# A change to a kernel

A Trainium2 kernel in raw Bass. Each change is traced through the code before it is run; then its result is given, and at the end why.

## The inputs

From the reference program:

~~~python
D_MODEL = 1024
BATCH = 1
SEQ = 512
DEPTH = 1
CONV_WIDTH = D_MODEL
CONV_KERNEL = 31
N_RET_HEADS = 8
RET_QK_DIM = D_MODEL // N_RET_HEADS
RET_V_DIM = 2 * RET_QK_DIM
RET_QK_WIDTH = N_RET_HEADS * RET_QK_DIM
RET_V_WIDTH = N_RET_HEADS * RET_V_DIM
RET_CHUNK = 128
ROPE_BASE = 10000.0
D_FF = 2816
FFN_CONV_KERNEL = 3
LN_EPS = 1e-5
DEEPNORM_ALPHA = (2.0 * DEPTH) ** 0.25
DEEPNORM_BETA = (8.0 * DEPTH) ** -0.25
N_MOD = 6
IN_SIZES = (RET_QK_WIDTH, RET_QK_WIDTH, RET_V_WIDTH, RET_V_WIDTH,
            CONV_WIDTH, CONV_WIDTH, D_MODEL, D_MODEL)
IN_WIDTH = sum(IN_SIZES)
IN_SPLITS = tuple(int(s) for s in np.cumsum(IN_SIZES)[:-1])
_first_inputs = first_inputs
_narrow_inputs = first_inputs
GRID_W = 64
CTX_LEN = 256
D_MIX = D_MODEL
HG_WIDTH = D_MIX // 2
HG_HEAD_DIM = 128
HG_HEADS = HG_WIDTH // HG_HEAD_DIM
ML_WIDTH = D_MIX - HG_WIDTH
ML_HEADS = 4
ML_V_DIM = ML_WIDTH // ML_HEADS
ML_QK_DIM = ML_V_DIM // 2
ML_QK_WIDTH = ML_HEADS * ML_QK_DIM
CONV_K = 3
def setup_inputs(seed=0):
    out = dict(first_inputs(seed))
    for name, value in second_inputs(seed + 1).items():
        if name != "x":
            out[name + "_2"] = value
    for name, value in third_inputs(seed + 2).items():
        if name != "x":
            out[name + "_3"] = value
    return out
def setup_inputs(seed=0):
    import zlib
    import numpy as np
    out = dict(_drawn_inputs(seed))
    spreads = {}
    factors = {'norm1_w_2': 3.003,
     'ml_conv_w_2': 7.916,
     'ml_conv_b_2': 115.197,
     'ml_norm_w_2': 5.507,
     'meta_tokens_3': 4.549,
     'attn_norm_g_3': 8.0,
     'mla_q_norm_g_3': 8.0,
     'w_uq_3': 3.714,
     'mla_kv_norm_g_3': 8.0,
     'ffn_norm_g_3': 8.0,
     'final_norm_g_3': 27.053}
    for name, (base, spread) in spreads.items():
        noise = np.random.default_rng([zlib.crc32(name.encode()), seed]).standard_normal(out[name].shape)
        drawn = base * np.exp(spread * noise) if base else spread * noise
        out[name] = jnp.asarray(drawn.astype(out[name].dtype))
    for name, factor in factors.items():
        out[name] = (out[name] * factor).astype(out[name].dtype)
    return out
~~~

## The kernel

This version passes the check below. Parts that the changes do not touch are left out, as marked.

~~~python
from contextlib import ExitStack
import numpy as np
import concourse.bass as bass
from concourse import mybir
F32 = mybir.dt.float32
F32R = mybir.dt.float32r
U8 = mybir.dt.uint8
I32 = mybir.dt.int32
ALU = mybir.AluOpType
ACT = mybir.ActivationFunctionType
AX = mybir.AxisListType
P = 128
D = 1024
DT = D // P
SEQ, CTX, META = 512, 256, 16
TOK = CTX + SEQ
LAT = CTX
FF = 2816
FT = FF // P
# ... lines 20 to 39 left out
RAW, PARTED = 3, 2
A_X = 0
A_XC = A_X + DT * SEQ
# ... lines 43 to 45 left out
A_S = A_LOW + PARTED * PIECE
ARENA = A_S + 32288
class Signal:
    def __init__(self, handle):
        self.sem, self.base = handle, 0
# ... lines 51 to 54 left out
class Arena:
    def __init__(self, below, above):
        self.below, self.above = below, above
# ... lines 58 to 62 left out
class Core:
    def __init__(self, nc, ctx, ap):
        self.nc, self.ap = nc, ap
        def sb(name, shape, dt=F32):
            return ctx.enter_context(nc.sbuf_tensor(name, shape, dt))
        def sig(name):
            self.signals.append(Signal(ctx.enter_context(nc.semaphore(name))))
            return self.signals[-1]
# ... lines 71 to 73 left out
        self.arena = Arena(sb("streams", [P, A_S]), sb("arena", [P, ARENA - A_S]))
# ... lines 75 to 77 left out
        self.vec = sb("vec", [P, NVEC])
        self.mod1 = sb("mod1", [P, 48])
        self.mod2 = sb("mod2", [P, 72, 2])
# ... lines 81 to 86 stand in the diff
        self.tri = sb("tri", [P, 2, P])
        self.rot32, self.rot96 = self.tri[:, 0, :], self.tri[:, 1, :]
        self.neg = sb("neg", [P, P])
        self.strip = sb("strip", [P, 4, P])
        self.sq = sb("sq", [P, 3, 512])
        self.rstd = sb("rstd", [P, 512])
        self.middle = self.rstd[:, 384:512]
# ... lines 94 to 99 stand in the diff
        self.X = self.a(A_X, DT, SEQ)
        self.XC = self.a(A_XC, DT, CTX)
        self.loaded = sig("loaded")
# ... lines 103 to 111 left out
        self.low_made = sig("low_made")
        self.piece_done = sig("piece_done")
        self.mod_done = sig("mod_done")
        self.bank_free = [sig(f"bank_free{b}") for b in range(8)]
        self.act_done = sig("act_done")
        self.dve_done = sig("dve_done")
        self.pe_done = sig("pe_done")
        self.parted = sig("parted")
        self.averaged = sig("averaged")
# ... lines 121 to 126 stand in the diff
        self.more = [sig(f"more{i}") for i in range(16)]
        self.bank_uses = [0] * 8
        self.bank_turn, self.bank_set = 0, range(8)
        self.pieces = []
# ... lines 131 to 136 left out
    def v(self, name, j=0, n=1):
        at = VEC_AT[name]
        return self.vec[:, at + j:at + j + n]
    def a(self, at, a, b):
        return self.arena[:, at:at + a * b].rearrange("p (a b) -> p a b", b=b)
    def as_terms(self, at, size):
        if (at, size) not in self.rounded:
            self.rounded[at, size] = self.nc.alloc_sbuf_tensor_at(f"terms_{at}_{size}", [P, size], F32R,
                                                                  offset=self.offset + 4 * at)
        return self.rounded[at, size]
    def r(self, at, a, b):
        return self.as_terms(at, a * b)[:, :].rearrange("p (a b) -> p a b", b=b)
    def take_bank(self):
        b = self.bank_set[self.bank_turn % len(self.bank_set)]
        self.bank_turn += 1
        self.bank_uses[b] += 1
        return b, self.bank_uses[b] - 1
# ... lines 154 to 156 left out
    def high(self, m):
        at = m % PARTED * PIECE
        return self.highs[:, at:at + self.pieces[self.dense_at[m]][1]]
    def low(self, m):
        at = m % PARTED * PIECE
        return self.lows[:, at:at + self.pieces[self.dense_at[m]][1]]
# ... lines 163 to 181 left out
    def make_high(self, act, m):
        if m >= len(self.dense_at):
            return
        n = self.dense_at[m]
        self.raw_there(act, n)
        if m >= PARTED:
            act.wait_ge(self.piece_done.sem, m - PARTED + 1)
        act.activation(self.high(m), self.raw(n), ACT.Copy).then_inc(self.high_made.sem, 1)
# ... lines 190 to 204 left out
    k.plan = {}
# ... lines 206 to 210 left out
    def dense(name, key=None, cuts=None, cols=P, tiles=None, mods=()):
        w = ap[name]
        tiles = tiles or range(w.shape[0])
        cuts = cuts or [(0, w.shape[2] // cols)]
        total, at = len(tiles) * len(cuts), 0
# ... lines 216 to 228 left out
        k.plan[key or name] = made
# ... lines 230 to 233 left out
    whole = [(0, 8), (8, 16), (16, 22)]
# ... lines 235 to 266 left out
    pieces, dense, counts = (), (), {}
    def sync(self, sp):
        pass
    def tensor(self, pe):
        pass
# ... lines 272 to 280 left out
class Modulation:
    def __init__(self, k, vector, out, junk):
        self.k, self.vector_of, self.out, self.junk = k, vector, out, junk
# ... lines 284 to 294 left out
    def before(self, dve, m):
        for q in self.k.rows_before[m] if m < len(self.k.rows_before) else ():
# ... lines 297 to 304 stand in the diff
        self.first, self.lead, self.last = first, None, None
        self.steps = len(self.tiles) // per
# ... lines 307 to 309 left out
        self.banks = [[k.take_bank() for _ in chunks] for _ in self.tiles]
# ... lines 311 to 317 left out
    def bank(self, n, c=0):
        a, b = self.chunks[c]
        return self.k.bank[self.banks[n][c][0]][:, :b - a]
    def free(self, n, c=0):
        return self.k.bank_free[self.banks[n][c][0]].sem, 1
    def evicted(self, eng, n, c=0):
        b, uses = self.banks[n][c]
        eng.wait_ge(self.k.bank_free[b].sem, uses + 1)
# ... lines 326 to 339 left out
    def tensor(self, pe):
        for i in range(self.steps):
            self.tensor_step(pe, i)
    def sweeps(self, pe):
        k, cols, norm, c = self.k, self.cols, self.paired, len(self.chunks) - 1
        pair = [(n, *self.tiles[n][0]) for n in range(2)]
        for n, m, _, _ in pair:
# ... lines 347 to 349 left out
        for n, m, _, kts in pair if c else ():
# ... lines 351 to 355 left out
        for n, m, _, kts in pair:
            pe.wait_ge(k.low_made.sem, m + 1)
            high, low = k.high(m), k.low(m)
# ... lines 359 to 364 left out
        for n, m, _, kts in pair:
# ... lines 366 to 370 left out
            mm.then_inc(k.piece_done.sem, 1)
    def three(self, pe, n, c, kk, kts):
        k, cols = self.k, self.cols
        m, _, _ = self.tiles[n][0]
        at, out = slice(kk * cols, (kk + 1) * cols), self.bank(n, c)
        x_high, x_low = self.src(kk, c)
        pe.matmul(out, k.high(m)[:, at], x_high, start=kk == 0, stop=False)
        pe.matmul(out, k.high(m)[:, at], x_low, start=False, stop=False)
        return pe.matmul(out, k.low(m)[:, at], x_high, start=False, stop=kk == kts - 1)
    def tensor_step(self, pe, i):
        k, cols = self.k, self.cols
# ... lines 382 to 388 stand in the diff
                    pe.wait_ge(k.bank_free[b].sem, uses)
            start, kts = self.tiles[n][0][1], self.tiles[n][-1][2]
            for m, a, b in self.tiles[n]:
                pe.wait_ge(k.low_made.sem, m + 1)
                high, low = k.high(m), k.low(m)
                for c in range(len(self.chunks)):
                    out = self.bank(n, c)
                    for kk in range(a, b):
                        if n == 0 and c == 0 and self.ready:
                            self.ready(pe, kk - start)
                        at = slice((kk - a) * cols, (kk - a + 1) * cols)
                        x_high, x_low = self.src(kk - start, c)
                        pe.matmul(out, high[:, at], x_high, start=kk == start, stop=False)
                        pe.matmul(out, high[:, at], x_low, start=False, stop=False)
                        mm = pe.matmul(out, low[:, at], x_high, start=False, stop=kk == kts - 1)
                mm.then_inc(k.piece_done.sem, 1)
    def some(self, pe, n, c, a, b, told=None):
        k, cols = self.k, self.cols
        m, _, kts = self.tiles[n][0]
        bank, uses = self.banks[n][c]
        if a == 0:
            if uses:
                pe.wait_ge(k.bank_free[bank].sem, uses)
            pe.wait_ge(k.low_made.sem, m + 1)
        high, low, out = k.high(m), k.low(m), self.bank(n, c)
        for kk in range(a, b):
            at = slice(kk * cols, (kk + 1) * cols)
            x_high, x_low = self.src(kk, c)
# ... lines 417 to 419 left out
        if b == kts:
            if c == len(self.chunks) - 1:
                mm.then_inc(k.piece_done.sem, 1)
# ... lines 423 to 427 left out
    def scalar_step(self, act, i):
        if self.lead:
            self.lead(act, i, self)
        for n in range(self.per * i, self.per * (i + 1)):
# ... lines 432 to 437 stand in the diff
    def vector(self, dve):
# ... lines 439 to 451 left out
class TokenDense(Dense):
    def __init__(self, k, name, src, rows, act, row=None, **rest):
        super().__init__(k, name, src, [(0, 512)] * len(rows), 1, act, **rest)
        self.rows, self.row = rows, row
    def bank(self, n, t=0):
        return self.k.bank[self.banks[n][t][0]][:self.rows[t], :]
    def tensor_step(self, pe, i):
        k = self.k
        for b, uses in self.banks[i]:
# ... lines 461 to 479 left out
def run(k, passes):
# ... lines 481 to 508 left out
    for p in in_turn():
# ... lines 510 to 516 stand in the diff
            squared = lambda j: early[j % len(early)]
        self.squared, self.slots = squared or (lambda j: k.sq[:, j % 3, :n]), nt if squared else 3
        self.gain, self.post, self.shift, self.parts, self.after = gain, post, shift, parts, after
# ... lines 520 to 523 left out
        self.sum_bank = k.take_bank()
        self.shifts = bool(post or shift)
# ... lines 526 to 537 stand in the diff
        w = self.strip
        for g in range(4):
# ... lines 540 to 542 left out
    def widen(self, pe, of, x):
        w = self.strip
        for g in range(4):
# ... lines 546 to 551 stand in the diff
        self.sums(pe)
        self.widened(pe)
    def bank_there(self, pe, of):
        if of[1]:
            pe.wait_ge(self.k.bank_free[of[0]].sem, of[1])
    def means_of(self, pe):
        k, nt = self.k, self.nt
# ... lines 559 to 568 left out
    def sums(self, pe):
        k, nt = self.k, self.nt
        self.bank_there(pe, self.sum_bank)
        for j in range(nt):
            if self.early:
                pe.wait_ge(*k.squared_early(j + 1))
            else:
                pe.wait_ge(*k.act_done(j + 1))
            self.by_strips(pe, self.sum_bank, self.squared(j), j == 0, j == nt - 1).then_inc(k.pe_done.sem, 1)
    def widened(self, pe):
        k = self.k
        pe.wait_ge(*k.inverted(1))
        self.widen(pe, self.sum_bank, k.rstd[:, :self.strip]).then_inc(k.widened.sem, 1)
    def scalar(self, act):
        if self.center:
# ... lines 584 to 589 stand in the diff
        act.wait_ge(*k.pe_done(1))
        if k.spread.base:
# ... lines 592 to 594 left out
    def early_square(self, act, j):
        k = self.k
        self.after(act, j)
        if j >= len(self.early):
            act.wait_ge(*k.pe_done(j - len(self.early) + 1))
        act.activation(self.squared(j), self.src(j), ACT.Square).then_inc(k.squared_early.sem, 1)
    def squares(self, act):
# ... lines 602 to 620 left out
    def shifted(self, act):
# ... lines 622 to 624 left out
        for j in range(self.nt):
            act.wait_ge(*k.dve_done(self.centred + 1 + j))
            bias = self.shift(j) if self.shift else 0.0
# ... lines 628 to 631 left out
            if self.parts:
                if self.post:
                    act.wait_ge(*k.act_done(done))
# ... lines 635 to 640 stand in the diff
        dve.wait_ge(*k.act_done((0 if self.early else self.nt) + self.act_each * (j + 1)))
        if self.shift and not self.post:
            ins = dve.scalar_tensor_tensor(low, self.whole(j), self.shift(j), high, ALU.add, ALU.subtract)
        else:
            ins = dve.tensor_tensor(low, self.whole(j), high, ALU.subtract)
        ins.then_inc(k.parted.sem, 1)
    def centring(self, dve):
        k = self.k
        dve.wait_ge(*k.spread(1))
        for j in range(self.nt):
            dve.tensor_tensor(self.whole(j), self.src(j), self.bank(self.mean_bank), ALU.subtract
                              ).then_inc(k.dve_done.sem, 1)
        dve.wait_ge(*k.dve_done(self.nt))
        dve.sem_inc(k.bank_free[self.mean_bank[0]].sem, 1)
    def inverse(self, dve):
        k, w = self.k, self.strip
        dve.wait_ge(*k.rooted(1))
        dve.reciprocal(k.rstd[:, :w], k.rstd[:, :w]).then_inc(k.inverted.sem, 1)
    def scaling(self, dve):
        k, nt = self.k, self.nt
        rstd = self.bank(self.sum_bank)
        dve.wait_ge(*k.widened(1))
        for j in range(nt):
            x = self.whole(j) if self.center else self.src(j)
            if self.gain:
                ins = dve.scalar_tensor_tensor(self.whole(j), x, self.gain(j), rstd, ALU.mult, ALU.mult)
            else:
                ins = dve.tensor_tensor(self.whole(j), x, rstd, ALU.mult)
            ins.then_inc(k.dve_done.sem, 1)
# ... lines 670 to 675 stand in the diff
                self.lows(dve, j)
    def vector(self, dve):
        if self.center:
# ... lines 679 to 681 left out
    def high_ready(self, eng, j):
        eng.wait_ge(*self.k.act_done(self.act_each * (j + 1 - self.nt)))
    def ready(self, eng, j):
        if self.parts:
            eng.wait_ge(*self.k.parted(j + 1 - self.nt))
        elif self.shifts:
# ... lines 688 to 693 stand in the diff
        self.squares_at = k.a(A_XC, heads, 512)
        self.banks = [k.take_bank() for _ in range(heads)]
        n = heads
        self.counts = {k.act_done: n, k.pe_done: n, k.rooted: n, k.inverted: n, k.widened: n, k.dve_done: 2 * n}
    def sums(self, pe):
        k = self.k
        for h, (b, uses) in enumerate(self.banks):
            if uses:
                pe.wait_ge(k.bank_free[b].sem, uses)
            pe.wait_ge(*k.act_done(h + 1))
            for g in range(4):
                mm = pe.matmul(k.bank[b][32 * g:32 * g + 32, :P], k.mean[:, 2, 0:32],
                               self.squares_at[:, h, g * P:(g + 1) * P], start=True, stop=True)
            mm.then_inc(k.pe_done.sem, 1)
    def widened(self, pe):
        k = self.k
        for h, (b, _) in enumerate(self.banks):
            pe.wait_ge(*k.inverted(h + 1))
            for g in range(4):
                mm = pe.matmul(k.bank[b][:, g * P:(g + 1) * P], k.strip[:, g, :], k.rstd[:, h * P:(h + 1) * P],
                               start=True, stop=True)
            mm.then_inc(k.widened.sem, 1)
    def squares(self, act):
# ... lines 717 to 722 left out
        for h, (b, _) in enumerate(self.banks):
# ... lines 724 to 740 left out
        for h, (b, _) in enumerate(self.banks):
# ... lines 742 to 745 left out
        for h, (b, _) in enumerate(self.banks):
            dve.wait_ge(*k.dve_done(self.heads + h + 1))
            dve.sem_inc(k.bank_free[b].sem, 1)
    def tensor(self, pe):
        self.sums(pe)
        self.widened(pe)
# ... lines 752 to 761 left out
    def __init__(self, k, src, parts, nt, after=None):
        self.k, self.src, self.parts, self.nt, self.after = k, src, parts, nt, after
        self.counts = {k.act_done: nt, k.parted: nt}
# ... lines 765 to 778 left out
        self.k, self.dense, self.norm, self.at = k, dense, norm, at
        self.counts = {s: dense.counts.get(s, 0) + norm.counts.get(s, 0) for s in (*dense.counts, *norm.counts)}
# ... lines 781 to 803 left out
    def tensor(self, pe):
        self.woven(pe, self.steps_of["pe"], self.dense.tensor_step)
# ... lines 806 to 827 left out
LAT_ONLY = [(0, SEQ)]
class Start(Pass):
    def __init__(self, k):
        self.k = k
        self.counts = {k.loaded: 16 * 8, k.x_loaded: 32, k.c_loaded: 16, k.c_made: 1, k.constants: 9}
# ... lines 833 to 839 left out
        tiles = slice(n * half, n * half + n)
# ... lines 841 to 875 left out
    def __init__(self, k, whole, gain, shift, parts):
        super().__init__(k, lambda j: k.X[:, j, :], whole, DT, SEQ, 0, LN_EPS, True, gain, None, shift, parts)
        self.counts[k.gained] = 2
    def sync(self, sp):
        self.k.fetch_to(sp, self.k.dense_at[PARTED - 1])
    def tensor(self, pe):
        pe.wait_ge(*self.k.x_loaded(0))
        pe.wait_ge(*self.k.constants(0))
        super().tensor(pe)
# ... lines 885 to 920 left out
    def __init__(self, k):
        self.k, self.taken = k, 0
# ... lines 923 to 960 left out
def to_tiles(k, name, src, chunks, func, dst, bias=None, ready=None, beside=None, paired=None):
# ... lines 962 to 966 left out
    return Dense(k, name, src, chunks, 1, act_evict, ready=ready, beside=beside, paired=paired)
class RowParts(Pass):
    def __init__(self, k):
        self.k, self.counts = k, {k.act_done: 1, k.constants: 3}
# ... lines 971 to 994 left out
    sums = value_sums(k)
# ... lines 996 to 1006 left out
    def __init__(self, k, done):
        self.k, self.done, self.counts = k, done, {k.loaded: 16}
# ... lines 1009 to 1073 left out
        self.counts = {self.swapped: n, self.folded: 4 * n, self.roped: 2 * n, self.scored: 4 * n,
                       self.weighted: 4 * n, self.summed: n, self.squared: 2 * n, self.copied: n, self.varied: n,
                       self.rooted: n, self.inverted: n, self.widened: n, self.normed: n, self.tabled: 16 * n}
        self.qk = k.a(B1_QK, 16, 512)
        self.decay = k.a(B1_DECAY, 2, 512)
        self.at = [0, 512, 896, 1152]
# ... lines 1080 to 1083 left out
        at = self.at[j]
# ... lines 1085 to 1088 left out
        bank, col = self.where[j]
# ... lines 1090 to 1213 left out
    def __init__(self, k, retention):
        self.k, self.retention, self.counts = k, retention, {k.c_loaded: 32, k.c_made: 2}
# ... lines 1216 to 1228 left out
    def __init__(self, k, down):
        self.k, self.down, self.counts = k, down, {k.c_loaded: 16, k.c_made: 1}
# ... lines 1231 to 1242 left out
    def __init__(self, k):
        self.k, self.counts = k, {k.gained: 2}
# ... lines 1245 to 1252 left out
    r, low, high = k.a(B1_QK, 16, 512), k.r(B1_QK, 16, 512), k.r(B1_V, 16, 512)
# ... lines 1254 to 1257 left out
    def lows(dve, i):
        dve.wait_ge(*k.act_done(i + 1))
        dve.tensor_tensor(low[:, i, :], r[:, i, :], high[:, i, :], ALU.subtract).then_inc(k.parted.sem, 1)
# ... lines 1261 to 1277 left out
def retention_out(k):
    gate = k.a(B1_GB, DT, 512)
    r_high, r_low = k.r(B1_V, 16, 512), k.r(B1_QK, 16, 512)
    high, low = k.r(B1_HIGH, DT, 512), k.r(B1_LOW, DT, 512)
    def act_evict(act, i, d):
        act.wait_ge(*k.dve_done(i + 1))
        act.activation(high[:, i, :], k.X[:, i, :], ACT.Copy).then_inc(k.act_done.sem, 1)
    def lows(dve, i):
        dve.wait_ge(*k.act_done(i + 1))
        dve.tensor_tensor(low[:, i, :], k.X[:, i, :], high[:, i, :], ALU.subtract).then_inc(k.parted.sem, 1)
    def dve_evict(dve, i, d):
# ... lines 1289 to 1298 left out
def residual(k, name, src, chunks, gate, alpha=1.0, ready=None, reloaded=False, x=None, squares=None):
# ... lines 1300 to 1302 left out
    def act_evict(act, i, d):
        if i == 0:
            if reloaded:
                act.wait_ge(*k.x_loaded(0))
# ... lines 1307 to 1330 stand in the diff
    return made
def behind(k, dense_squares, norm):
    dense_squares.append(norm)
    return norm
# ... lines 1335 to 1340 stand in the diff
    def scalar(self, act):
        k = self.k
        act.wait_ge(*k.parted(0))
        act.dma_start(k.X, k.ap["x_t"].rearrange("(k p) t -> p k t", p=P)).then_inc(k.x_loaded.sem, 16)
def conv_up(k, src, parts, norm):
    y = k.stage
    def lows(dve, i):
        dve.wait_ge(*k.act_done(4 * i + 4))
        dve.tensor_tensor(parts(i)[1], y[:, i % 2, 0, :512], parts(i)[0], ALU.subtract).then_inc(k.parted.sem, 1)
    def act_evict(act, i, d):
        if i >= 2:
            act.wait_ge(*k.parted(i - 1))
        for g in range(2):
            d.done(act, 2 * i + g)
            act.activation(y[:, i % 2, g, :512], d.bank(2 * i + g), ACT.Identity, bias=k.v("ffn_b", 2 * i + g),
                           scale=k.v("ffn_w", 6 * i + 3 * g + 2)).then_inc(k.act_done.sem, 1)
# ... lines 1357 to 1360 left out
    def dve_evict(dve, i, d):
# ... lines 1362 to 1366 left out
        for g in range(2):
            dve.wait_ge(*k.dve_done(3 * i + g + 1))
            out = y[:, i % 2, g, 2:512]
            dve.scalar_tensor_tensor(out, d.bank(2 * i + g)[:, :510], k.v("ffn_w", 6 * i + 3 * g), out,
                                     ALU.mult, ALU.add).then_inc(*d.free(2 * i + g))
# ... lines 1372 to 1375 left out
        dve.tensor_tensor(y[:, i % 2, 0, :512], y[:, i % 2, 0, :512], y[:, i % 2, 1, :512], ALU.mult
                          ).then_inc(k.dve_done.sem, 1)
        if i == FT - 1:
# ... lines 1379 to 1385 stand in the diff
    def whole(i):
        return k.stage[:, i % 2, :, :].rearrange("p a b -> p (a b)")
    def lows(dve, i):
        dve.wait_ge(*k.act_done(i + 1))
        dve.tensor_tensor(parts(i)[1], whole(i)[:, :total], parts(i)[0], ALU.subtract).then_inc(k.parted.sem, 1)
# ... lines 1391 to 1396 stand in the diff
        for c in range(nch):
# ... lines 1398 to 1403 stand in the diff
            d.evicted(dve, 2 * i, c)
            dve.tensor_tensor(s, s, d.bank(2 * i + 1, c), ALU.mult).then_inc(*d.free(2 * i + 1, c))
        if i:
# ... lines 1407 to 1413 stand in the diff
    def sync(self, sp):
# ... lines 1415 to 1417 left out
def terms(k, high_at, low_at, n, width):
    high, low = k.r(high_at, n, width), k.r(low_at, n, width)
    return lambda j: (high[:, j, :], low[:, j, :])
def block_one(k):
# ... lines 1422 to 1435 left out
    whole = k.a(B1_V, DT, SEQ)
# ... lines 1437 to 1476 left out
    centred = k.a(B1_HIDDEN, DT, SEQ)
    second = Norm(k, lambda j: k.X[:, j, :], lambda j: centred[:, j, :], DT, SEQ, 0, LN_EPS, True,
                  lambda j: k.gain[:, 1, j:j + 1], None, lambda j: k.mod1[:, 24 + j:25 + j], h, ln1.ready)
    hidden = terms(k, B1_HIDDEN, B1_HIDDEN + FT * SEQ, FT, SEQ)
    up = conv_up(k, h_src, hidden, second)
# ... lines 1482 to 1509 left out
ML_RUN = A_XC
# ... lines 1511 to 1520 left out
LAST_HIDDEN = A_S + 8192
BOTH = [(0, CTX), (CTX, TOK)]
class SecondGains(Pass):
    def __init__(self, k, rows, a, b, gains, gates):
        self.k, self.rows, self.a, self.b, self.gains, self.gates = k, rows, a, b, gains, gates
        self.counts = {k.gained: 2}
# ... lines 1527 to 1532 left out
        for at, w in self.gains:
            ins = dve.scalar_tensor_tensor(k.gain[:, at, :], k.mod2[:, 24 * (at // 2) + 8:24 * (at // 2) + 16, w], 1.0,
                                           k.v(f"norm{at // 2 + 1}", 0, 8), ALU.add, ALU.mult)
        for at, t, w in self.gates:
# ... lines 1537 to 1554 left out
    both = [k.arena[:, A_XC + 2 * TOK:A_XC + 2 * TOK + 512], k.arena[:, B2_WORK + 3 * TOK:B2_WORK + 3 * TOK + 512]]
# ... lines 1556 to 1560 left out
    gated, ready, scored, merged, turned, turn_copied, kv_done, states, summed, taken, placed = k.more[0:11]
# ... lines 1562 to 1582 left out
    def bank(n, lev):
        return B[(8 * n + lev) % 3]
# ... lines 1585 to 1773 left out
        self.tiles = [(d, i) for d in (self.of_keys, self.of_queries, self.of_gates) for i in range(d.steps)]
# ... lines 1775 to 1780 left out
    def low(self, gp, n):
        d, i = self.tiles[n]
        d.gpsimd_step(gp, i)
# ... lines 1784 to 1792 left out
        at = ML_QX + 512 * t if t < 2 else ML_X + 512 * (t - 2)
# ... lines 1794 to 1809 left out
    def there(self, eng):
        for t in range(2):
            for c in range(2):
                self.of_keys.evicted(eng, t, c)
# ... lines 1814 to 1842 left out
        at = ML_DIAG + P * (9 * t + tap)
# ... lines 1844 to 1851 left out
        bank, uses = self.banks[t]
# ... lines 1853 to 1861 left out
        bank, _ = self.banks[t]
# ... lines 1863 to 1867 left out
    def __init__(self, k, gates, heads, chain, inputs):
        self.k, self.gates, self.heads, self.chain, self.inputs = k, gates, heads, chain, inputs
        self.counts = dict(heads.counts)
        self.counts.update({chain.smoothed: 3, chain.folded: 2, chain.scanned: 10, k.loaded: 16,
                            inputs.tapped: 24, inputs.weights_made: 2, inputs.queries_in: 2})
        inputs.banks = [k.take_bank() for _ in range(2)]
# ... lines 1874 to 1880 left out
    def tensor(self, pe):
        self.heads.sums(pe)
        self.gates.tensor(pe)
        self.heads.widened(pe)
        for t in range(2):
            self.inputs.smoothed(pe, t)
# ... lines 1887 to 1911 left out
    sums = k.arena[:, ML_RUN:ML_RUN + 2 * TOK].rearrange("p (d t) -> p d t", t=TOK)
# ... lines 1913 to 1915 left out
    def __init__(self, k):
        self.k = k
        self.raw, self.sums, self.top = gate_rows(k)
        self.soft = k.a(ML_SOFT, 2, TOK)
        self.ones = k.arena[:, ML_ONES:ML_ONES + TOK]
        self.smoothed, self.folded, self.scanned = k.more[0:3]
# ... lines 1922 to 1934 left out
        act.activation(soft, soft, ACT.Exp, scale=-1.0).then_inc(self.smoothed.sem, 1)
        act.wait_ge(*self.smoothed(2))
        act.activation(soft, soft, ACT.Ln, bias=1.0).then_inc(self.smoothed.sem, 1)
# ... lines 1938 to 1951 left out
        ones, sums, top, scanned = self.ones, self.sums, self.top, self.scanned
# ... lines 1953 to 1985 left out
    spread, negated, clipped, weighed, scored, probed, summed, saved, bounded, inverted, widened, finished, placed = \
# ... lines 1987 to 2181 left out
    meta, whole = k.a(A_XC, DT, META), k.a(A_XC + 256, DT, META)
    high, low = k.r(B3_HIGH, DT, META + SEQ), k.r(B3_LOW, DT, META + SEQ)
# ... lines 2184 to 2187 left out
    def __init__(self, k):
        self.k, self.counts = k, {k.loaded: 16, k.c_loaded: 64}
# ... lines 2190 to 2203 left out
def block_two(k, before, down_one):
# ... lines 2205 to 2249 left out
    passes.append(to_tiles(k, "w_f2", src, BOTH, ACT.Copy, lambda i, c: fpre[:, i, slice(*BOTH[c])],
                           ready=lambda pe, kk: pe.wait_ge(*k.parted(kk + 1 - DT))))
# ... lines 2252 to 2263 left out
    hidden = terms(k, LAST_HIDDEN, LAST_HIDDEN + FT * SEQ, FT, SEQ)
    first = Halves(k, lambda j: outs[j], h, HEADS2)
    heads = HeadNorms(k, k.a(ML_OUT, HEADS2, 512), "ml_norm", k.a(ML_O, HEADS2, 512), HEADS2)
    halves = Halves(k, lambda j: outs[HEADS2 + j], lambda j: h(HEADS2 + j), HEADS2, heads.ready)
# ... lines 2268 to 2277 stand in the diff
    slots = [k.arena[:, A_XC + 512 * j:A_XC + 512 * (j + 1)] for j in (1, 2, 3)] + [k.sq[:, j, :] for j in (1, 2, 0)]
    slots += [k.arena[:, at:at + 512] for at in (ARENA - 1040, ARENA - 528)]
# ... lines 2280 to 2289 left out
KEYS = [(0, META)] + [(a, a + P) for a in QUERY]
# ... lines 2291 to 2345 left out
    def bias(self, b):
        at = A3_BIAS + BIAS_AT[b]
        return self.k.arena[:, at:at + WIDTH[b]]
# ... lines 2349 to 2432 left out
        def there(tile, c=0):
            dense, i = self.tiles[tile]
            return lambda eng, j: dense.evicted(eng, i + j, c)
# ... lines 2436 to 2745 left out
    def __init__(self, k):
        self.k, self.counts = k, {k.loaded: 32}
# ... lines 2748 to 2751 left out
    def tensor(self, pe):
        pe.wait_ge(*self.k.loaded(32))
class Over(Pass):
    def __init__(self, mixing):
        self.mixing = mixing
    def tensor(self, pe):
        self.mixing.over(pe)
def block_three(k, before):
# ... lines 2760 to 2780 left out
    def pair(h):
# ... lines 2782 to 2797 left out
    normed = k.a(LAST_HIDDEN, DT, SEQ)
    hidden = terms(k, LAST_HIDDEN, LAST_HIDDEN + FT * SEQ, FT, SEQ)
# ... lines 2800 to 2809 stand in the diff
    return [halves, mixed, middle, up, down, final]
class Store(Pass):
    def __init__(self, k, last, out):
        self.k, self.last, self.out = k, last, out
    def sync(self, sp):
        k = self.k
        rows = self.out.rearrange("(k p) t -> p k t", p=P)
        for j in range(DT):
            self.last.ready(sp, j)
            sp.dma_start(rows[:, j, :], k.X[:, j, :]).then_inc(k.stored.sem, 16)
# ... lines 2820 to 3004 left out
~~~

## The check

Each version is built for the chip and then run in the instruction-level simulator with its race detector on. The run must end, and the outputs must be finite and agree with the reference within bounds. A version can fail by a data race, a semaphore race, a deadlock, NaN or inf, wrong values, a read of memory that it has not written, or a refusal by the build. The simulator fills memory that was never written with NaN and refuses most reads of bytes that still belong to an earlier tile.

## Change 1, to the kernel above

~~~diff
--- before.py
+++ after.py
@@ -81,6 +81,7 @@
         self.gain = sb("gain", [P, 8, DT])
         self.eps = sb("eps", [P, 2])
         self.unused = sb("unused", [P, 1])
+        self.bent = sb("bent", [P, 4])
         self.ident = sb("ident", [P, P])
         self.rot = sb("rot", [P, P])
         self.masks = sb("masks", [P, 16, P], U8)
@@ -94,6 +95,7 @@
         at = nc.sbuf_base
         self.stage = sb("stage", [P, 2, 2, 516])
         self.stage_r = nc.alloc_sbuf_tensor_at("stage_r", [P, 2064], F32R, offset=at)
+        self.shift_r = self.as_terms(ARENA - 1056, 2 * DT)[:, :].rearrange("p (a b) -> p a b", b=2)
         self.row, self.row_r = self.arena.above[:, ARENA - A_S - 2048:], self.as_terms(ARENA - 2048, 2048)
         self.highs, self.lows = self.as_terms(A_HIGH, PARTED * PIECE), self.as_terms(A_LOW, PARTED * PIECE)
         self.bank = [ctx.enter_context(nc.psum_tensor(f"bank{i}", [P, 512], F32)) for i in range(8)]
@@ -121,6 +123,14 @@
         self.spread = sig("spread")
         self.rooted = sig("rooted")
         self.squared_early = sig("squared_early")
+        self.ahead_high = sig("ahead_high")
+        self.ahead_low = sig("ahead_low")
+        self.roots_kept = sig("roots_kept")
+        self.shift_high = sig("shift_high")
+        self.shift_parted = sig("shift_parted")
+        self.shift_summed = sig("shift_summed")
+        self.ahead_gated = sig("ahead_gated")
+        self.ahead_made = sig("ahead_made")
         self.inverted = sig("inverted")
         self.widened = sig("widened")
         self.stored = sig("stored")
@@ -297,8 +307,10 @@
             self.row(dve, q)
 class Dense(Pass):
     def __init__(self, k, name, src, chunks, per=1, act=None, dve=None, counts=None, ready=None, first=None,
-                 beside=None, paired=None):
-        self.beside, self.paired = beside, paired
+                 beside=None, paired=None, ahead=None):
+        self.beside, self.paired, self.ahead = beside, paired, ahead
+        if ahead:
+            ahead.dense = self
         self.k, self.src, self.chunks, self.per = k, src, chunks, per
         self.tiles = k.plan[name]
         self.act_evict, self.dve_evict, self.counts, self.ready = act, dve, counts or {}, ready
@@ -382,7 +394,7 @@
         if self.paired and i == 0:
             self.sweeps(pe)
         for n in range(self.per * i, self.per * (i + 1)):
-            if self.paired and n < 2:
+            if self.paired and n < 2 or self.ahead and n < self.ahead.tiles:
                 continue
             for b, uses in self.banks[n]:
                 if uses:
@@ -432,6 +444,8 @@
             for m, _, _ in self.tiles[n]:
                 if self.last and m == self.tiles[-1][-1][0]:
                     self.last(act)
+                if self.ahead and m + PARTED in self.ahead.after_tile.values():
+                    continue
                 self.k.make_high(act, m + PARTED)
         if self.act_evict:
             self.act_evict(act, i, self)
@@ -510,7 +524,7 @@
         pass
 class Norm(Pass):
     def __init__(self, k, src, whole, nt, n, mean, eps, center, gain=None, post=None, shift=None, parts=None,
-                 after=None, squared=None, early=None):
+                 after=None, squared=None, early=None, ahead=None):
         self.k, self.src, self.whole, self.nt, self.n, self.center = k, src, whole, nt, n, center
         self.early, self.lows_last = early, False
         if early:
@@ -526,12 +540,15 @@
         self.means = 1 if center else 0
         self.centred = nt if center else 0
         self.act_each = (1 if post or not parts else 0) + (1 if parts else 0) if self.shifts or parts else 0
+        self.ahead = ahead
         self.counts = {k.pe_done: self.means + nt, k.act_done: nt + nt * self.act_each,
                        k.dve_done: self.centred + nt, k.parted: nt if parts else 0,
                        k.rooted: 1, k.inverted: 1, k.widened: 1, k.averaged: self.means, k.spread: self.means}
         if early:
             self.counts[k.squared_early] = nt
             self.counts[k.act_done] -= nt
+        if ahead:
+            self.counts.update(ahead.counts)
     def bank(self, of):
         return self.k.bank[of[0]][:, :self.n]
     def by_strips(self, pe, of, x, start, stop):
@@ -546,6 +563,9 @@
             mm = pe.matmul(self.k.bank[of[0]][:, g * w:(g + 1) * w], self.k.strip[:, g, :], x, start=True, stop=True)
         return mm
     def tensor(self, pe):
+        if self.ahead:
+            self.ahead.tensor(pe, self)
+            return
         if self.center:
             self.means_of(pe)
             self.means_widened(pe)
@@ -584,6 +604,8 @@
             self.averages(act)
         self.squares(act)
         self.root(act)
+        if self.ahead:
+            self.ahead.keep_roots(act, self)
         self.shifted(act)
     def averages(self, act):
         k = self.k
@@ -635,6 +657,8 @@
                 act.activation(self.parts(j)[0], self.whole(j), ACT.Identity, bias=0.0 if self.post else bias
                                ).then_inc(k.act_done.sem, 1)
                 done += 1
+            if self.ahead:
+                self.ahead.next_high(act, j)
     def lows(self, dve, j):
         k = self.k
         high, low = self.parts(j)
@@ -670,6 +694,8 @@
             if self.parts and j >= 1 and not self.lows_last:
                 self.lows(dve, j - 1)
         dve.wait_ge(*k.dve_done(self.centred + nt))
+        if self.ahead:
+            dve.wait_ge(*k.roots_kept(1))
         dve.sem_inc(k.bank_free[self.sum_bank[0]].sem, 1)
         if self.parts:
             for j in range(0 if self.lows_last else nt - 1, nt):
@@ -688,6 +714,98 @@
             eng.wait_ge(*self.k.act_done(j + 1 - self.nt))
         else:
             eng.wait_ge(*self.k.dve_done(j + 1 - self.nt))
+class Ahead:
+    def __init__(self, k, name, x, gain, parts, tiles, shift=None):
+        self.k, self.x, self.gain, self.parts, self.shift = k, x, gain, parts, shift
+        self.tiles, self.dense = tiles, None
+        self.pieces = [t[0][0] for t in k.plan[name][:tiles + PARTED]]
+        self.after_tile = dict(zip((1, 4, 7), self.pieces[PARTED:2 * tiles - 1 if tiles > 2 else 2 * PARTED]))
+        self.counts = {k.ahead_high: DT, k.ahead_low: DT, k.roots_kept: 1}
+        if shift:
+            self.shift_bank = k.take_bank()
+            self.counts.update({k.shift_high: 1, k.shift_parted: 1, k.shift_summed: tiles})
+    def high(self, act, j):
+        act.activation(self.parts(j)[0], self.x(j), ACT.Identity, scale=self.gain(j)).then_inc(self.k.ahead_high.sem, 1)
+    def low(self, dve, j):
+        k = self.k
+        dve.wait_ge(*k.ahead_high(j + 1))
+        high, low = self.parts(j)
+        dve.scalar_tensor_tensor(low, self.x(j), self.gain(j), high, ALU.mult, ALU.subtract).then_inc(k.ahead_low.sem, 1)
+    def shift_highs(self, act):
+        if self.shift:
+            act.activation(self.k.shift_r[:, :, 0], self.shift, ACT.Copy).then_inc(self.k.shift_high.sem, 1)
+    def shift_lows(self, dve):
+        k = self.k
+        if self.shift:
+            dve.wait_ge(*k.shift_high(1))
+            dve.tensor_tensor(k.shift_r[:, :, 1], self.shift, k.shift_r[:, :, 0], ALU.subtract
+                              ).then_inc(k.shift_parted.sem, 1)
+    def some(self, pe, n, a, b):
+        k, d = self.k, self.dense
+        m, c = self.pieces[n], len(d.chunks) - 1
+        high, low, out = k.high(m), k.low(m), d.bank(n, c)
+        if a == 0:
+            bank, uses = d.banks[n][c]
+            if uses:
+                pe.wait_ge(k.bank_free[bank].sem, uses)
+            pe.wait_ge(k.low_made.sem, m + 1)
+        for kk in range(a, b):
+            if n == 0:
+                pe.wait_ge(*k.ahead_low(kk + 1))
+            x_high, x_low = self.parts(kk)
+            at = slice(kk * P, (kk + 1) * P)
+            pe.matmul(out, high[:, at], x_high, start=kk == 0, stop=False)
+            pe.matmul(out, high[:, at], x_low, start=False, stop=False)
+            mm = pe.matmul(out, low[:, at], x_high, start=False, stop=kk == DT - 1)
+        if b < DT:
+            return
+        if self.shift:
+            bank, uses = self.shift_bank
+            if n == 0:
+                pe.wait_ge(*k.shift_parted(1))
+                if uses:
+                    pe.wait_ge(k.bank_free[bank].sem, uses)
+            out = k.bank[bank][:, 2 * n:2 * n + 2]
+            for kk in range(DT):
+                at = slice(kk * P, (kk + 1) * P)
+                pe.matmul(out, high[:, at], k.shift_r[:, kk, :], start=kk == 0, stop=False)
+                mm = pe.matmul(out, low[:, at], k.shift_r[:, kk, :], start=False, stop=kk == DT - 1)
+        mm.then_inc(k.piece_done.sem, 1)
+    def tensor(self, pe, norm):
+        self.some(pe, 0, 0, 2)
+        norm.sums(pe)
+        self.some(pe, 0, 2, 5)
+        norm.widened(pe)
+        self.some(pe, 0, 5, DT)
+        for n in range(1, self.tiles):
+            self.some(pe, n, 0, DT)
+    def keep_roots(self, act, norm):
+        k = self.k
+        act.wait_ge(*k.widened(1))
+        act.activation(k.rstd[:, :], norm.bank(norm.sum_bank), ACT.Copy).then_inc(k.roots_kept.sem, 1)
+    def next_high(self, act, j):
+        if j in self.after_tile:
+            self.k.make_high(act, self.after_tile[j])
+    def there(self, eng, n):
+        eng.wait_ge(self.k.piece_done.sem, self.pieces[n] + 1)
+    def scaled(self, dve, n, out):
+        self.there(dve, n)
+        dve.tensor_tensor(out, self.dense.bank(n, len(self.dense.chunks) - 1), self.k.rstd[:, :], ALU.mult
+                          ).then_inc(*self.dense.free(n, len(self.dense.chunks) - 1))
+    def sum_shift(self, dve, n):
+        k = self.k
+        if self.shift:
+            self.there(dve, n)
+            dve.tensor_reduce(k.bent[:, n:n + 1], k.bank[self.shift_bank[0]][:, 2 * n:2 * n + 2], AX.X, ALU.add
+                              ).then_inc(k.shift_summed.sem, 1)
+            if n == self.tiles - 1:
+                dve.wait_ge(*k.shift_summed(self.tiles))
+                dve.sem_inc(k.bank_free[self.shift_bank[0]].sem, 1)
+    def bias(self, eng, n):
+        if not self.shift:
+            return 0.0
+        eng.wait_ge(*self.k.shift_summed(n + 1 - self.tiles))
+        return self.k.bent[:, n:n + 1]
 class HeadNorms(Pass):
     def __init__(self, k, out, weight, gate, heads):
         self.k, self.out, self.weight, self.gate, self.heads = k, out, weight, gate, heads
@@ -1307,24 +1425,38 @@
             for n in range(DT):
                 act.activation(tile(n, 0), tile(n, 0), ACT.Copy, scale=alpha).then_inc(k.act_done.sem, 1)
     def act_square(act, i, d):
+        ahead = squares[0].ahead
         if i:
             squares[0].early_square(act, i - 1)
+            if ahead:
+                ahead.high(act, i - 1)
+        elif ahead:
+            ahead.shift_highs(act)
         if i == DT - 1:
             k.roots_next(act)
     def act_last(act):
         squares[0].early_square(act, DT - 1)
+        if squares[0].ahead:
+            squares[0].ahead.high(act, DT - 1)
     def act_roots(act, i, d):
         if alpha != 1.0:
             act_evict(act, i, d)
         if i == DT - 2 and squares is None:
             k.roots_next(act)
     def dve_evict(dve, i, d):
+        ahead = squares[0].ahead if squares else None
+        if ahead and i:
+            ahead.low(dve, i - 1)
+        elif ahead:
+            ahead.shift_lows(dve)
         d.done(dve, i)
         if alpha != 1.0:
             dve.wait_ge(*k.act_done(i + 1))
         for c in reversed(range(nch)):
             dve.scalar_tensor_tensor(tile(i, c), d.bank(i, c), gate(i, c) if gate else 1.0, tile(i, c),
                                      ALU.mult, ALU.add).then_inc(*d.free(i, c))
+        if ahead and i == DT - 1:
+            ahead.low(dve, i)
     made = Dense(k, name, src, chunks, 1, act_roots, dve_evict, {k.act_done: DT} if alpha != 1.0 else None, ready)
     if squares is not None:
         made.lead, made.last = act_square, act_last
@@ -1335,6 +1467,11 @@
 def staged_slots(k):
     staged = k.stage[:, :, :, :].rearrange("p a b c -> p (a b c)")
     return [staged[:, 512 * j:512 * (j + 1)] for j in range(4)] + [k.sq[:, j, :] for j in (1, 2, 0)]
+def last_hidden(k, gain, name, shift=None):
+    high = k.r(LAST_HIDDEN + (FT - DT) * SEQ, DT, SEQ)
+    low = k.r(LAST_HIDDEN + (2 * FT - DT) * SEQ, DT, SEQ)
+    slots = staged_slots(k) + [k.arena[:, LAST_HIDDEN + DT * SEQ:LAST_HIDDEN + (DT + 1) * SEQ]]
+    return Ahead(k, name, lambda j: k.X[:, j, :], gain, lambda j: (high[:, j, :], low[:, j, :]), 4, shift), slots
 class Reload(Pass):
     def __init__(self, k):
         self.k, self.counts = k, {k.x_loaded: 16}
@@ -1379,7 +1516,7 @@
             lows(dve, i)
     return Dense(k, "w_up", src, LAT_ONLY, 2, act_evict, dve_evict,
                  {k.act_done: 4 * FT, k.dve_done: 3 * FT, k.parted: FT}, paired=norm)
-def swiglu(k, name, src, chunks, parts, n, norm):
+def swiglu(k, name, src, chunks, parts, n, norm, ahead=None):
     widths = [b - a for a, b in chunks]
     at = [sum(widths[:c]) for c in range(len(chunks))]
     nch, total = len(chunks), sum(widths)
@@ -1391,6 +1528,13 @@
     def act_evict(act, i, d):
         if i >= 2:
             act.wait_ge(*k.parted(i - 1))
+        if ahead and 2 * i < ahead.tiles:
+            s = whole(i)[:, :total]
+            d.evicted(act, 2 * i)
+            act.activation(s, s, ACT.Silu, bias=ahead.bias(act, 2 * i)).then_inc(k.ahead_gated.sem, 1)
+            act.wait_ge(*k.ahead_made(i + 1))
+            act.activation(parts(i)[0], s, ACT.Copy).then_inc(k.act_done.sem, 1)
+            return
         d.done(act, 2 * i)
         for c in range(nch):
             act.activation(whole(i)[:, at[c]:at[c] + widths[c]], d.bank(2 * i, c), ACT.Silu).then_inc(*d.free(2 * i, c))
@@ -1398,6 +1542,19 @@
             d.evicted(act, 2 * i + 1, c)
         act.activation(parts(i)[0], whole(i)[:, :total], ACT.Copy).then_inc(k.act_done.sem, 1)
     def dve_evict(dve, i, d):
+        if ahead and 2 * i < ahead.tiles:
+            s, up = whole(i)[:, :total], k.sq[:, i % 2, :]
+            ahead.sum_shift(dve, 2 * i)
+            ahead.scaled(dve, 2 * i, s)
+            ahead.sum_shift(dve, 2 * i + 1)
+            ahead.scaled(dve, 2 * i + 1, up)
+            dve.wait_ge(*k.ahead_gated(i + 1))
+            d.evicted(dve, 2 * i + 1)
+            dve.scalar_tensor_tensor(s, up, ahead.bias(dve, 2 * i + 1), s, ALU.add, ALU.mult
+                                     ).then_inc(k.ahead_made.sem, 1)
+            if i:
+                lows(dve, i - 1)
+            return
         d.done(dve, 2 * i + 1)
         for c in range(nch):
             s = whole(i)[:, at[c]:at[c] + widths[c]]
@@ -1407,7 +1564,10 @@
             lows(dve, i - 1)
         if i == n - 1:
             lows(dve, i)
-    return Dense(k, name, src, chunks, 2, act_evict, dve_evict, {k.act_done: n, k.parted: n}, paired=norm)
+    counts = {k.act_done: n, k.parted: n}
+    if ahead:
+        counts.update({k.ahead_gated: ahead.tiles // 2, k.ahead_made: ahead.tiles // 2})
+    return Dense(k, name, src, chunks, 2, act_evict, dve_evict, counts, paired=None if ahead else norm, ahead=ahead)
 class LoadContext(Pass):
     def __init__(self, k):
         self.k, self.counts = k, {k.loaded: 16}
@@ -2268,10 +2428,11 @@
     of_out, of_down = [], []
     out = residual(k, "w_out2", lambda kk, c: h(kk), LAT_ONLY, lambda n, c: k.mod2[:, 40 + n:41 + n, 0], 1.0,
                    parted_before(k, DT), squares=of_out)
+    ahead, slots = last_hidden(k, lambda j: k.gain[:, 4, j:j + 1], "ffn2_w1", k.mod2[:, 48:56, 0])
     third = behind(k, of_out, Norm(k, lambda j: k.X[:, j, :], lambda j: normed[:, j, :], DT, SEQ, 0, RMS_EPS, False,
                                    lambda j: k.gain[:, 4, j:j + 1], None, lambda j: k.mod2[:, 48 + j:49 + j, 0], h,
-                                   out.evicted, early=staged_slots(k)))
-    up = swiglu(k, "ffn2_w1", lambda kk, c: h(kk), LAT_ONLY, hidden, FT, third)
+                                   out.evicted, early=slots, ahead=ahead))
+    up = swiglu(k, "ffn2_w1", lambda kk, c: h(kk), LAT_ONLY, hidden, FT, third, ahead)
     down = residual(k, "ffn2_w2", lambda kk, c: hidden(kk), LAT_ONLY, lambda n, c: k.gain[:, 7, n:n + 1], 1.0,
                     parted_before(k, FT), squares=of_down)
     meta = Beside(k, down, meta_norm(k), sums=4, squares=2, root=4, inverse=4, widened=5, shifted=5, scaling=5)
@@ -2800,10 +2961,11 @@
     halves = Halves(k, lambda j: out[:, j, :], h, DT)
     of_mixed, of_down = [], []
     mixed = residual(k, "w_o3", lambda kk, c: h(kk), LAT_ONLY, None, 1.0, parted_before(k, DT), squares=of_mixed)
+    ahead, slots = last_hidden(k, lambda j: k.v("ffn_norm", j), "w_gu3")
     middle = behind(k, of_mixed, Norm(k, lambda j: k.X[:, j, :], lambda j: normed[:, j, :], DT, SEQ, 0, RMS_EPS, False,
                                       lambda j: k.v("ffn_norm", j), parts=h, after=mixed.evicted,
-                                      early=staged_slots(k)))
-    up = swiglu(k, "w_gu3", lambda kk, c: h(kk), LAT_ONLY, hidden, FT, middle)
+                                      early=slots, ahead=ahead))
+    up = swiglu(k, "w_gu3", lambda kk, c: h(kk), LAT_ONLY, hidden, FT, middle, ahead)
     down = residual(k, "w_down3", lambda kk, c: hidden(kk), LAT_ONLY, None, 1.0, parted_before(k, FT), squares=of_down)
     final = behind(k, of_down, Norm(k, lambda j: k.X[:, j, :], lambda j: k.X[:, j, :], DT, SEQ, 0, RMS_EPS, False,
                                     lambda j: k.v("fnorm3", j), after=down.evicted, early=staged_slots(k)))
~~~

### Trace

1. The diff in order:
   - `Core`: `bent` [P,4]; `shift_r` is F32R, 16 words at ARENA-1056; eight new semaphores.
   - `Dense`: an `ahead` option. `tensor_step` skips tiles below `ahead.tiles`; `scalar_step` skips `make_high` for pieces in `after_tile`.
   - `Norm`: an `ahead` option. Its counts are merged; PE order, root copy, early `make_high` and the `roots_kept` wait change.
   - `Ahead`: runs four tiles on gain-scaled, unnormalised x, with a shift product in its own bank.
   - `residual`: makes ahead highs and lows beside the early squares.
   - `last_hidden`: places the ahead terms and an eighth slot.
   - `swiglu`: new eviction for pairs 0 and 1; `paired` becomes None.
   - Blocks two (with shift) and three (without): wire it in.

2. Does `shift_r` overlap live bytes? LAST_HIDDEN is A_S+8192, and `hidden` takes 2*22*512 = 22528 words, ending at A_S+30720. ARENA-1056 is A_S+31232, ending at A_S+31248. The block-two slots start at ARENA-1040 = A_S+31248, so they touch without overlapping. The row buffer covers these words, but its users are in omitted lines.

3. Do the ahead terms collide with their neighbours? High is A_S+15360 to 19456, which is `hidden` high 14 to 21. Low is A_S+26624 to 30720, which is `hidden` low 14 to 21. `normed` ends at A_S+12288, where the eighth slot starts, ending at A_S+12800. `hidden(14)` is written only after tile 28, later on PE than tiles 0 to 3. Where `h` and the sources of `w_out2` and `w_o3` lie is in omitted lines.

4. Pieces: `pieces` holds 6 entries, p0 to p5. The slice for four tiles gives `pieces[2:7]`, and the zip with (1, 4, 7) yields p2, p3, p4. `scalar_step` skips exactly those at tiles 0, 1, 2, and tile 3 makes p5. No piece is made twice or missed.

5. Can `next_high` block ACT in a cycle? At j=1 it waits for p0, at j=4 for p1, at j=7 for p2. PE finishes these through `ahead_low`, `widened`, `shift_parted` and bank frees from the previous Dense, none of which need `shifted`. p2's low needs high p2, made at j=1. No cycle shows.

6. Root copy: `keep_roots` waits `widened(1)` and reads the sum bank while DVE `scaling` may read it too. Both wait on the same `widened`, and nothing orders ACT against DVE there. The Trainium skill's PSUM page says ScalarE and VectorE reads of one bank and quadrant collide. ACT goes from `keep_roots` to `shifted`, while DVE starts `scaling` straight after `widened`, so this overlap is a candidate data race. Whether this simulator counts two reads as a conflict is not shown.

7. The bytes of `rstd`: the copy overwrites `k.rstd[:, :]`, which PE read in `widen`. `widened` is incremented by the last of those matmuls, and PE matmuls complete in order. That closes it.

8. Who makes tile 4 wait for `h`? The removed `paired=norm` took `sweeps` with it, and `swiglu` passes no `ready`; n==0 is skipped in any case. Tile 4 waits for its bank and `low_made` of p4. High p4 follows all eight ACT highs, but DVE's `self.lows(dve, j - 1)` for 6 and the final one for 7 come after scaling 7. No printed wait connects those lows to PE tile 4. Tile 5 is covered: p5 is made after `act_evict(0)`, which waits on DVE work issued after the lows. Tile 4's `x_low` for the last kk is therefore a second candidate race, likely benign in time, since ACT and GpSimd must first process p4.

9. Semaphore bases: `self.sem, self.base = handle, 0` is a count base advanced by each pass's `counts`. The evidence is the cross-pass waits such as `k.parted(j + 1 - self.nt)`, read in the pass after the norm; the exact lines of `run` are omitted. So a signal counted by the norm has base B in `out` and in the norm, and B+count in `up`.
   - `ahead_high`, `ahead_low`: incremented in `out`, waited at j+1 and kk+1 in `out` and the norm at base B. Consistent.
   - `shift_high(1)` in `out`, `shift_parted(1)` and `roots_kept(1)` in the norm: base B, consistent.
   - `ahead_gated`, `ahead_made`: counted, incremented and waited in `up`. i=0 needs 1 and i=1 needs 2. Consistent.

10. `shift_summed`: `self.counts.update({k.shift_high: 1, k.shift_parted: 1, k.shift_summed: tiles})` goes into the norm's counts through `self.counts.update(ahead.counts)`, so 4 are charged to the norm. The increments, however, come from `sum_shift`, called only in `swiglu`'s `dve_evict`, in `up`, where the base is B+4.
   - `bias` allows for this: `k.shift_summed(n + 1 - self.tiles)` gives B+1 at n=0 and B+4 at n=3. Met.
   - `sum_shift` at n=3 does not: `dve.wait_ge(*k.shift_summed(self.tiles))` gives B+4+4 = B+8.

11. Can anything reach B+8? `sum_shift` adds one at n=0, 1, 2, 3, so the semaphore stands at B+4 after i=1's second reduce. Block three's `last_hidden(k, ..., "w_gu3")` passes no shift, so nothing adds later. DVE stands at this wait before `scaled(dve, 3, up)`. ACT then waits for `ahead_made(2)`, and the shift bank is never freed. With eight banks, tile 6 takes that bank and PE stops too. This follows on every schedule of block two.

12. Remaining operands: `scalar_tensor_tensor` with `up` and `s` in SBUF is ordinary. `tensor_reduce` reads two fp32 PSUM words per tile. `k.sq` and stage are written in `up` only after `piece_done` of p0, behind the sums on PE. The early squares there are spent.

13. Weighing: the race candidates in steps 6 and 8 depend on how the detector treats shared reads and unordered lows. The wait in step 10 asks for eight increments where four exist and cannot be met on any schedule. The forecast is that DVE hangs in block two's feed-forward, with the unordered `h` lows or the shared bank read as the alternative report.

Verdict before the run: it deadlocks (chance of passing: 5 in 100).

### Result

The version failed with a data race.

~~~text
PsumBankConflict: PSUM bank conflict (core 0): Activation READ(bank5) and the earlier DVE READ(bank5) both use PSUM bank 5, partitions 0-31, and nothing orders them: the earlier instruction is DVE instruction #1729 and engine Activation is only synchronized with DVE instructions through #1727.
Prior Instruction I-23474 : DVE TensorScalarPtr out=[dt.float32@arena_set+8704:[[32288, 128], [1, 512]]] in=[dt.float32@streams_set+512:[[13312, 128], [1, 512]], dt.float32@gain_set+33:[[64, 128], [1, 1]], dt.float32@bank5_set:[[512, 128], [1, 512]]] op0=AluOpType.mult reverse0=False op1=AluOpType.mult reverse1=False apply_transpose=False is_tensor_scalar_addr=False is_scalar_tensor_tensor=True is_tensor_tensor_scan=False negate_second_output=False  update:S[dve_done]++1
Current Instruction I-22464 : ACT Activation wait:S[widened]>=18 out=[dt.float32@rstd_set:[[512, 128], [1, 512]]] in=[dt.float32@bank5_set:[[512, 128], [1, 512]], 0, 1, 0] func=ActivationFunctionType.Copy  update:S[roots_kept]++1
~~~

## Trying a fix

Step 6 found this. Activation I-22464 is `keep_roots`; DVE I-23474 is `scaling` at j=1 (`gain_set+33`), instruction #1729, past the #1727 that Activation is synchronized with. Both follow `widened` and read bank 5. DVE must wait for `roots_kept` before its first scaling read.

~~~diff
--- before.py
+++ after.py
@@ -397,4 +397,6 @@
             if self.paired and n < 2 or self.ahead and n < self.ahead.tiles:
                 continue
+            if self.ahead and n == self.ahead.tiles:
+                pe.wait_ge(*k.parted(0))
             for b, uses in self.banks[n]:
                 if uses:
@@ -685,4 +687,6 @@
         rstd = self.bank(self.sum_bank)
         dve.wait_ge(*k.widened(1))
+        if self.ahead:
+            dve.wait_ge(*k.roots_kept(1))
         for j in range(nt):
             x = self.whole(j) if self.center else self.src(j)
@@ -695,6 +699,4 @@
                 self.lows(dve, j - 1)
         dve.wait_ge(*k.dve_done(self.centred + nt))
-        if self.ahead:
-            dve.wait_ge(*k.roots_kept(1))
         dve.sem_inc(k.bank_free[self.sum_bank[0]].sem, 1)
         if self.parts:
@@ -796,9 +798,9 @@
         k = self.k
         if self.shift:
-            self.there(dve, n)
+            self.there(dve, self.tiles - 1)
             dve.tensor_reduce(k.bent[:, n:n + 1], k.bank[self.shift_bank[0]][:, 2 * n:2 * n + 2], AX.X, ALU.add
                               ).then_inc(k.shift_summed.sem, 1)
             if n == self.tiles - 1:
-                dve.wait_ge(*k.shift_summed(self.tiles))
+                dve.wait_ge(*k.shift_summed(0))
                 dve.sem_inc(k.bank_free[self.shift_bank[0]].sem, 1)
     def bias(self, eng, n):
~~~

The copy now precedes every scaling read. Three hidden faults are closed too: `sum_shift` waits for the last ahead tile, since PE still writes that bank; its final wait becomes `shift_summed(0)`, B+4 instead of B+8; tile 4 waits for `parted(0)`, all eight `h` lows. None of these waits depends on a later eviction, so no cycle appears. Overlaps with left-out users of the row buffer or the `hidden` region remain the main risk. Chance of passing: 77 in 100.

The patched version passed the check.

The passing run confirms the order that `roots_kept` adds; the patched version was not run on a chip. This cures the fault, but DVE's scaling no longer overlaps ACT's copy, and in block two the first `scaled` waits for all four ahead tiles on PE. The other three mends came in the same run, so none is proven alone, and the B+4 and B+8 of the forecast rest on the left-out lines of `run`.

## Why change 1 failed

The rule is on the Trainium skill's PSUM page: two engines on one bank and quadrant collide, reads against reads included, and colliding readers mostly get wrong data. A shared producer signal does not order its two readers. Before the change ACT had no copy of this bank to make after `widened`, so DVE read it alone. On a chip the change would likely do harm (not run).

The trace in hindsight. Step 6 found the pair, then left it open with "Whether this simulator counts two reads as a conflict is not shown." The PSUM page names reads against reads, and the two lack an order on every schedule. They come in the norm, before `up`, where the predicted hang lies, so the conflict was met first.

The hang of steps 10 and 11 still follows, given the count rule that step 9 infers. It was never reached in a run.

Step 8's tile 4 without a wait for the last lows is also sound and was not shown by a run, though "likely benign in time" rests on no ordering.

Step 12 passed over a further pair. The first `tensor_reduce` is ordered behind PE's early ahead tiles through `next_high`, but by no printed wait behind the shift matmuls of the last two, which write the same bank: the high that the last `lows` waits for comes before the `make_high` at j=7, the one that waits for the third tile. The patched version waits for the last ahead tile there; no run tested that line alone.

To carry over. When a change adds a second engine's read of a PSUM bank and quadrant, look for waits that order the two reads against each other, directly or through other engines. A common producer signal alone does not.
